# Dilated attention: the last rotary add on GpSimd split by head pair, with the score matmuls' waits rearranged to match

A Trainium2 kernel in raw Bass, reviewed for correctness before it was run.

## The reference

~~~python
import jax, jax.numpy as jnp
from jax import lax
import numpy as np
D_MODEL = 1024
BATCH = 1
SEQ = 256
DEPTH = 1
CHUNK = 64
HEAD_DIM = 64
N_HEADS_SB = 4
N_HEADS_CH = 8
CONV_CH = 256
CONV_WIDTH = 3
N_PREV_CHUNKS = 8
BAND = (N_PREV_CHUNKS + 1) * CHUNK
REL_CLIP = 128
Q_BLOCK = 128
D_SB = N_HEADS_SB * HEAD_DIM
D_CH = N_HEADS_CH * HEAD_DIM
D_MIX = D_SB + D_CH + CONV_CH
D_IN = 3 * D_SB + 3 * D_CH + 3 * CONV_CH
N_OUT_GROUPS = D_MIX // HEAD_DIM
D_FF = ((8 * D_MODEL // 3 + 255) // 256) * 256
EPS = 1e-6
def rmsnorm(x, w):
    xf = x.astype(jnp.float32)
    y = xf * lax.rsqrt(jnp.mean(xf * xf, axis=-1, keepdims=True) + EPS)
    return (y * w.astype(jnp.float32)).astype(x.dtype)
def group_rmsnorm(y, w):
    b, s, _ = y.shape
    yg = y.astype(jnp.float32).reshape(b, s, N_OUT_GROUPS, HEAD_DIM)
    yg = yg * lax.rsqrt(jnp.mean(yg * yg, axis=-1, keepdims=True) + EPS)
    return (yg.reshape(b, s, D_MIX) * w.astype(jnp.float32)).astype(y.dtype)
def to_heads(t):
    b, s, _ = t.shape
    return t.reshape(b, s, -1, HEAD_DIM).transpose(0, 2, 1, 3)
def from_heads(t):
    b, h, s, d = t.shape
    return t.transpose(0, 2, 1, 3).reshape(b, s, h * d)
def stick_breaking_attention(q, k, v):
    b, h, s, d = q.shape
    n = s // Q_BLOCK
    qb = (q.astype(jnp.float32) * (d ** -0.5)).reshape(b, h, n, Q_BLOCK, d)
    kb = k.astype(jnp.float32).reshape(b, h, n, Q_BLOCK, d)
    vb = v.astype(jnp.float32).reshape(b, h, n, Q_BLOCK, d)
    idx = jnp.arange(Q_BLOCK)
    after_mat = (idx[:, None] > idx[None, :]).astype(jnp.float32)
    diag_mask = idx[None, :] < idx[:, None]
    out = jnp.zeros((b, h, n, Q_BLOCK, d), jnp.float32)
    carry = jnp.zeros((b, h, n, Q_BLOCK), jnp.float32)
    for o in range(n):
        z = jnp.einsum('bhnqd,bhnkd->bhnqk', qb[:, :, o:], kb[:, :, :n - o])
        log_rest = jax.nn.log_sigmoid(-z)
        if o == 0:
            log_rest = jnp.where(diag_mask, log_rest, 0.0)
        after = jnp.einsum('bhnqj,js->bhnqs', log_rest, after_mat) + carry[:, :, o:, :, None]
        w = jnp.exp(jax.nn.log_sigmoid(z) + after)
        if o == 0:
            w = jnp.where(diag_mask, w, 0.0)
        out = out.at[:, :, o:].add(jnp.einsum('bhnqk,bhnkd->bhnqd', w, vb[:, :, :n - o]))
        carry = carry.at[:, :, o:].add(jnp.sum(log_rest, axis=-1))
    return out.reshape(b, h, s, d).astype(v.dtype)
def chunked_relpos_attention(q, k, v, rel_bias):
    b, h, s, d = q.shape
    nc = s // CHUNK
    pad = N_PREV_CHUNKS * CHUNK
    qc = (q.astype(jnp.float32) * (d ** -0.5)).reshape(b, h, nc, CHUNK, d)
    kpad = jnp.pad(k, ((0, 0), (0, 0), (pad, 0), (0, 0))).reshape(b, h, nc + N_PREV_CHUNKS, CHUNK, d)
    vpad = jnp.pad(v, ((0, 0), (0, 0), (pad, 0), (0, 0))).reshape(b, h, nc + N_PREV_CHUNKS, CHUNK, d)
    band_idx = jnp.arange(nc)[:, None] + jnp.arange(N_PREV_CHUNKS + 1)[None, :]
    kb = kpad[:, :, band_idx].reshape(b, h, nc, BAND, d).astype(jnp.float32)
    vb = vpad[:, :, band_idx].reshape(b, h, nc, BAND, d).astype(jnp.float32)
    scores = jnp.einsum('bhcqd,bhckd->bhcqk', qc, kb)
    p = jnp.arange(CHUNK)[:, None]
    m = jnp.arange(BAND)[None, :]
    rel = jnp.clip(N_PREV_CHUNKS * CHUNK + p - m, -REL_CLIP, REL_CLIP) + REL_CLIP
    bias = rel_bias.astype(jnp.float32)[:, rel]
    valid = jnp.repeat(band_idx >= N_PREV_CHUNKS, CHUNK, axis=1)
    scores = jnp.where(valid[None, None, :, None, :], scores + bias[None, :, None], -jnp.inf)
    probs = jax.nn.softmax(scores, axis=-1)
    out = jnp.einsum('bhcqk,bhckd->bhcqd', probs, vb)
    return out.reshape(b, h, s, d).astype(v.dtype)
def short_conv_mixer(gate_b, gate_c, xc, conv_w):
    hc = gate_c * xc
    y = lax.conv_general_dilated(
        hc, conv_w[:, None, :].astype(hc.dtype), window_strides=(1,),
        padding=[(CONV_WIDTH - 1, 0)], dimension_numbers=('NWC', 'WIO', 'NWC'),
        feature_group_count=CONV_CH)
    return gate_b * y
def swiglu(x, w_gate, w_up, w_down):
    return (jax.nn.silu(x @ w_gate) * (x @ w_up)) @ w_down
def first_inputs(seed: int = 0) -> dict:
    key = jax.random.key(seed)
    ks = jax.random.split(key, 14)
    f32 = jnp.float32
    def gain(k, n):
        return 1.0 + 0.02 * jax.random.normal(k, (DEPTH, n), f32)
    return {
        "x": jax.random.normal(ks[0], (BATCH, SEQ, D_MODEL), f32),
        "attn_norm_w": gain(ks[1], D_MODEL),
        "w_in": jax.random.normal(ks[2], (DEPTH, D_MODEL, D_IN), f32) * D_MODEL ** -0.5,
        "q_norm_w": gain(ks[3], HEAD_DIM),
        "k_norm_w": gain(ks[4], HEAD_DIM),
        "rel_bias": 0.1 * jax.random.normal(ks[5], (DEPTH, N_HEADS_CH, 2 * REL_CLIP + 1), f32),
        "conv_w": jax.random.normal(ks[6], (DEPTH, CONV_WIDTH, CONV_CH), f32) * CONV_WIDTH ** -0.5,
        "out_norm_w": gain(ks[7], D_MIX),
        "w_out": jax.random.normal(ks[8], (DEPTH, D_MIX, D_MODEL), f32) * D_MIX ** -0.5,
        "ffn_norm_w": gain(ks[9], D_MODEL),
        "w_gate": jax.random.normal(ks[10], (DEPTH, D_MODEL, D_FF), f32) * D_MODEL ** -0.5,
        "w_up": jax.random.normal(ks[11], (DEPTH, D_MODEL, D_FF), f32) * D_MODEL ** -0.5,
        "w_down": jax.random.normal(ks[12], (DEPTH, D_FF, D_MODEL), f32) * D_FF ** -0.5,
    }
def first_block(x, attn_norm_w, w_in, q_norm_w, k_norm_w, rel_bias, conv_w, out_norm_w,
              w_out, ffn_norm_w, w_gate, w_up, w_down):
    widths = [D_SB] * 3 + [D_CH] * 3 + [CONV_CH] * 3
    split_points = [int(v) for v in np.cumsum(widths)[:-1]]
    for l in range(DEPTH):
        h = rmsnorm(x, attn_norm_w[l])
        proj = h @ w_in[l]
        (q_a, k_a, v_a, q_b, k_b, v_b, g_b, g_c, x_c) = jnp.split(proj, split_points, axis=-1)
        y_sb = from_heads(stick_breaking_attention(to_heads(q_a), to_heads(k_a), to_heads(v_a)))
        qh = rmsnorm(to_heads(q_b), q_norm_w[l])
        kh = rmsnorm(to_heads(k_b), k_norm_w[l])
        y_ch = from_heads(chunked_relpos_attention(qh, kh, to_heads(v_b), rel_bias[l]))
        y_cv = short_conv_mixer(g_b, g_c, x_c, conv_w[l])
        y = group_rmsnorm(jnp.concatenate([y_sb, y_ch, y_cv], axis=-1), out_norm_w[l])
        x = x + y @ w_out[l]
        x = x + swiglu(rmsnorm(x, ffn_norm_w[l]), w_gate[l], w_up[l], w_down[l])
    return x
GMLP_WIDTH = 768
GMLP_GROUPS = 4
GMLP_GROUP_DIM = GMLP_WIDTH // GMLP_GROUPS
GMLP_CHUNK = 128
HEADS_PER_GROUP = 4
DILATED_GROUPS = ((128, 1), (512, 4), (2048, 16))
N_ATTN_GROUPS = 3
N_ATTN_HEADS = N_ATTN_GROUPS * HEADS_PER_GROUP
ATTN_WIDTH = N_ATTN_HEADS * HEAD_DIM
ATTN_OUT_WIDTH = HEADS_PER_GROUP * HEAD_DIM
ATTN_BLOCK = 128
ROPE_THETA = 500000.0
ROT_DIM = HEAD_DIM // 4
N_BRANCHES = 2
IN_WIDTH = 2 * GMLP_WIDTH + 3 * ATTN_WIDTH + N_BRANCHES * D_MODEL
D_FF_2 = 2816
def rms_norm(x, g):
    xf = x.astype(jnp.float32)
    y = xf * lax.rsqrt(jnp.mean(xf * xf, axis=-1, keepdims=True) + EPS)
    return (y * g.astype(jnp.float32)).astype(x.dtype)
def apply_partial_rope(t, cos, sin):
    half = ROT_DIM // 2
    rot = t[..., :ROT_DIM].astype(jnp.float32)
    t1, t2 = rot[..., :half], rot[..., half:]
    rotated = jnp.concatenate([t1 * cos - t2 * sin, t1 * sin + t2 * cos], axis=-1)
    return jnp.concatenate([rotated.astype(t.dtype), t[..., ROT_DIM:]], axis=-1)
def chunked_spatial_gating(z, norm_g, w_s, b_s):
    b, s, _ = z.shape
    u, v = z[..., :GMLP_WIDTH], z[..., GMLP_WIDTH:]
    v = rms_norm(v, norm_g)
    n_chunks = s // GMLP_CHUNK
    vg = v.reshape(b, n_chunks, GMLP_CHUNK, GMLP_GROUPS, GMLP_GROUP_DIM)
    causal = jnp.tril(jnp.ones((GMLP_CHUNK, GMLP_CHUNK), dtype=bool))
    w = jnp.where(causal[None], w_s, jnp.zeros_like(w_s))
    mixed = jnp.einsum('gts,bcsgd->bctgd', w, vg) + b_s.T[None, None, :, :, None]
    return u * mixed.reshape(b, s, GMLP_WIDTH)
def banded_window_attention(q, k, v, steps):
    n, l, h, dh = q.shape
    nb = -(-l // ATTN_BLOCK)
    pad = nb * ATTN_BLOCK - l
    def blocks(t):
        t = jnp.pad(t, ((0, 0), (0, pad), (0, 0), (0, 0)))
        return t.reshape(n, nb, ATTN_BLOCK, h, dh)
    def with_prev(t):
        prev = jnp.pad(t, ((0, 0), (1, 0), (0, 0), (0, 0), (0, 0)))[:, :-1]
        return jnp.concatenate([prev, t], axis=2)
    qb = blocks(q)
    kc = with_prev(blocks(k))
    vc = with_prev(blocks(v))
    scores = jnp.einsum('nbqhd,nbkhd->nbhqk', qb, kc,
                        preferred_element_type=jnp.float32) * (HEAD_DIM ** -0.5)
    qi = jnp.arange(ATTN_BLOCK)[:, None]
    ki = jnp.arange(2 * ATTN_BLOCK)[None, :]
    dist = ATTN_BLOCK + qi - ki
    band = (dist >= 0) & (dist <= steps)
    first_ok = (jnp.arange(nb)[:, None, None] > 0) | (ki[None] >= ATTN_BLOCK)
    valid = band[None] & first_ok
    scores = jnp.where(valid[None, :, None], scores, -jnp.inf)
    m = jnp.max(scores, axis=-1, keepdims=True)
    p = jnp.exp(scores - m)
    den = jnp.sum(p, axis=-1, keepdims=True)
    out = jnp.einsum('nbhqk,nbkhd->nbqhd', (p / den).astype(v.dtype), vc)
    lse = (m + jnp.log(den))[..., 0]
    lse = lse.transpose(0, 1, 3, 2).reshape(n, nb * ATTN_BLOCK, h)[:, :l]
    out = out.reshape(n, nb * ATTN_BLOCK, h, dh)[:, :l]
    return out, lse
def dilated_mixture_attention(q, k, v):
    b, s = q.shape[:2]
    outs, lses = [], []
    for g, (window, dil) in enumerate(DILATED_GROUPS):
        lo, hi = g * HEADS_PER_GROUP, (g + 1) * HEADS_PER_GROUP
        sub = s // dil
        def to_residue(t):
            t = t[:, :, lo:hi].reshape(b, sub, dil, HEADS_PER_GROUP, HEAD_DIM)
            return t.transpose(0, 2, 1, 3, 4).reshape(b * dil, sub, HEADS_PER_GROUP, HEAD_DIM)
        o, lse = banded_window_attention(to_residue(q), to_residue(k), to_residue(v), window // dil)
        o = o.reshape(b, dil, sub, HEADS_PER_GROUP, HEAD_DIM).transpose(0, 2, 1, 3, 4)
        lse = lse.reshape(b, dil, sub, HEADS_PER_GROUP).transpose(0, 2, 1, 3)
        outs.append(o.reshape(b, s, HEADS_PER_GROUP, HEAD_DIM))
        lses.append(lse.reshape(b, s, HEADS_PER_GROUP))
    o_all = jnp.stack(outs, axis=3)
    alpha = jax.nn.softmax(jnp.stack(lses, axis=-1), axis=-1)
    mixed = jnp.einsum('bshg,bshgd->bshd', alpha.astype(o_all.dtype), o_all)
    return mixed.reshape(b, s, ATTN_OUT_WIDTH)
def causal_depthwise_conv(a, w, bias):
    s = a.shape[1]
    a_pad = jnp.pad(a, ((0, 0), (CONV_WIDTH - 1, 0), (0, 0)))
    y = a_pad[:, 0:s] * w[0]
    for j in range(1, CONV_WIDTH):
        y = y + a_pad[:, j:j + s] * w[j]
    return y + bias
def second_inputs(seed: int = 0) -> dict:
    key = jax.random.key(seed)
    ks = jax.random.split(key, 16)
    f32 = jnp.float32
    nrm = lambda k, shape, scale: jax.random.normal(k, shape, f32) * scale
    return {
        "x": nrm(ks[0], (BATCH, SEQ, D_MODEL), 1.0),
        "positions": jnp.broadcast_to(jnp.arange(SEQ, dtype=jnp.int32), (BATCH, SEQ)),
        "mix_norm_g": 1.0 + nrm(ks[1], (DEPTH, D_MODEL), 0.02),
        "w_in": nrm(ks[2], (DEPTH, D_MODEL, IN_WIDTH), D_MODEL ** -0.5),
        "gmlp_norm_g": 1.0 + nrm(ks[3], (DEPTH, GMLP_WIDTH), 0.02),
        "w_spatial": nrm(ks[4], (DEPTH, GMLP_GROUPS, GMLP_CHUNK, GMLP_CHUNK), GMLP_CHUNK ** -0.5),
        "b_spatial": 1.0 + nrm(ks[5], (DEPTH, GMLP_GROUPS, GMLP_CHUNK), 0.1),
        "w_branch_a": nrm(ks[6], (DEPTH, GMLP_WIDTH, D_MODEL), GMLP_WIDTH ** -0.5),
        "w_branch_b": nrm(ks[7], (DEPTH, ATTN_OUT_WIDTH, D_MODEL), ATTN_OUT_WIDTH ** -0.5),
        "w_out": nrm(ks[8], (DEPTH, D_MODEL, D_MODEL), D_MODEL ** -0.5),
        "ffn_norm_g": 1.0 + nrm(ks[9], (DEPTH, D_MODEL), 0.02),
        "w_up": nrm(ks[10], (DEPTH, D_MODEL, 2 * D_FF_2), D_MODEL ** -0.5),
        "conv_w": nrm(ks[11], (DEPTH, CONV_WIDTH, D_FF_2), CONV_WIDTH ** -0.5),
        "conv_b": nrm(ks[12], (DEPTH, D_FF_2), 0.01),
        "w_down": nrm(ks[13], (DEPTH, D_FF_2, D_MODEL), D_FF_2 ** -0.5),
        "final_norm_g": 1.0 + nrm(ks[14], (D_MODEL,), 0.02),
    }
def second_block(x, positions, mix_norm_g, w_in, gmlp_norm_g, w_spatial, b_spatial,
              w_branch_a, w_branch_b, w_out, ffn_norm_g, w_up, conv_w, conv_b,
              w_down, final_norm_g):
    b, s, _ = x.shape
    inv_freq = ROPE_THETA ** (-jnp.arange(0, ROT_DIM, 2, dtype=jnp.float32) / ROT_DIM)
    ang = positions.astype(jnp.float32)[..., None] * inv_freq
    cos = jnp.cos(ang)[:, :, None, :]
    sin = jnp.sin(ang)[:, :, None, :]
    splits = [2 * GMLP_WIDTH, 2 * GMLP_WIDTH + ATTN_WIDTH,
              2 * GMLP_WIDTH + 2 * ATTN_WIDTH, 2 * GMLP_WIDTH + 3 * ATTN_WIDTH]
    for layer in range(DEPTH):
        h = rms_norm(x, mix_norm_g[layer])
        proj = h @ w_in[layer]
        z_a, q, k, v, gate_logits = jnp.split(proj, splits, axis=-1)
        y_a = chunked_spatial_gating(jax.nn.gelu(z_a, approximate=False),
                                     gmlp_norm_g[layer], w_spatial[layer], b_spatial[layer])
        q = apply_partial_rope(q.reshape(b, s, N_ATTN_HEADS, HEAD_DIM), cos, sin)
        k = apply_partial_rope(k.reshape(b, s, N_ATTN_HEADS, HEAD_DIM), cos, sin)
        v = v.reshape(b, s, N_ATTN_HEADS, HEAD_DIM)
        y_b = dilated_mixture_attention(q, k, v)
        gates = jax.nn.sigmoid(gate_logits.reshape(b, s, N_BRANCHES, D_MODEL))
        merged = gates[:, :, 0] * (y_a @ w_branch_a[layer]) + gates[:, :, 1] * (y_b @ w_branch_b[layer])
        x = x + merged @ w_out[layer]
        h2 = rms_norm(x, ffn_norm_g[layer])
        up = h2 @ w_up[layer]
        a, val = up[..., :D_FF_2], up[..., D_FF_2:]
        a = causal_depthwise_conv(a, conv_w[layer], conv_b[layer])
        x = x + (jax.nn.gelu(a, approximate=False) * val) @ w_down[layer]
    return rms_norm(x, final_norm_g)
def setup_inputs(seed=0):
    out = dict(first_inputs(seed))
    for name, value in second_inputs(seed + 1).items():
        if name != "x":
            out[name + "_2"] = value
    return out
def reference(
    x, attn_norm_w, w_in, q_norm_w, k_norm_w, rel_bias, conv_w, out_norm_w, w_out, ffn_norm_w,
    w_gate, w_up, w_down, positions_2, mix_norm_g_2, w_in_2, gmlp_norm_g_2, w_spatial_2,
    b_spatial_2, w_branch_a_2, w_branch_b_2, w_out_2, ffn_norm_g_2, w_up_2, conv_w_2, conv_b_2,
    w_down_2, final_norm_g_2,
):
    x = first_block(
        x, attn_norm_w, w_in, q_norm_w, k_norm_w, rel_bias, conv_w, out_norm_w, w_out,
        ffn_norm_w, w_gate, w_up, w_down,
    )
    return second_block(
        x, positions_2, mix_norm_g_2, w_in_2, gmlp_norm_g_2, w_spatial_2, b_spatial_2,
        w_branch_a_2, w_branch_b_2, w_out_2, ffn_norm_g_2, w_up_2, conv_w_2, conv_b_2, w_down_2,
        final_norm_g_2,
    )
_drawn_inputs = setup_inputs
def setup_inputs(seed=0):
    import zlib
    import numpy as np
    out = dict(_drawn_inputs(seed))
    spreads = {}
    factors = {'q_norm_w': 4.219,
     'k_norm_w': 5.337,
     'out_norm_w': 3.388,
     'ffn_norm_w': 4.665,
     'mix_norm_g_2': 7.198,
     'gmlp_norm_g_2': 27.676,
     'ffn_norm_g_2': 16.537,
     'conv_b_2': 47.222,
     'final_norm_g_2': 8.111,
     'b_spatial_2': 3.419}
    for name, (base, spread) in spreads.items():
        noise = np.random.default_rng([zlib.crc32(name.encode()), seed]).standard_normal(out[name].shape)
        drawn = base * np.exp(spread * noise) if base else spread * noise
        out[name] = __import__('jax').numpy.asarray(drawn.astype(out[name].dtype))
    for name, factor in factors.items():
        out[name] = (out[name] * factor).astype(out[name].dtype)
    return out
~~~

## The kernel before

This version passed the check below.

Parts that the change does not touch are left out, as marked.

~~~python
import concourse.bass as bass
from concourse import mybir
import numpy as np
F32 = mybir.dt.float32
F32R = mybir.dt.float32r
I32 = mybir.dt.int32
ALU = mybir.AluOpType
ACT = mybir.ActivationFunctionType
AX = mybir.AxisListType
D = 1024
FF = 2816
NF = FF // 128
KT = D // 128
EPS = 1e-6
BIG = 1.0e30
HOLD = 4
WARM = 9
LAST = 640
UNIT = 1024
XT = 264
GROUPS_1 = [(0, 512), (512, 256), (768, 512), (1280, 512), (1792, 512)]
CONV_COLS = [2560, 2816, 2688, 2944, 2304, 2432]
GROUPS_2 = [[(3072, 256), (768, 256)], [(3328, 512)], [(1024, 512)]]
QK_COLS = 1536
GATES_AHEAD = 3
MIX_ORDER = [0, 1, 2, 3, 6, 7, 4, 5]
GATE_COLS = 3840
V_ON, V_QK, V_CW, V_GG, V_C2, V_CB, V_N = 0, 8, 10, 16, 22, 88, 110
MAGIC = 1.5 * 2.0 ** 23
TWO_PI = 6.283185307179586
TP_HI = round(TWO_PI * 1024) / 1024
TP_LO = TWO_PI - TP_HI
PI_32 = 3.1415925
INV_FREQ = [1.0, 0.1939227432012558, 0.03760603070259094, 0.007292664609849453, 0.0014142135623842478,
            0.00027424818836152554, 5.3182957344688475e-05, 1.0313385246263351e-05]
TURNS = {8: -1.6105975943630455, 16: 2.3772461169130457, 24: -0.8939688666801969}
# ... lines 37 to 55 left out
def weight_units():
# ... lines 57 to 64 left out
    def ffn(gate, up, up0, down):
        for what, f in ffn_steps():
            if what == "up":
                groups(up, [(up0, 512)])
            elif what == "dn":
                units.append([(down, f, 0, D)])
            else:
# ... lines 72 to 90 left out
    for what, d in merge_steps():
        if what == "gate":
            for b in range(2):
                tiles("w_in_2", GATE_COLS + b * D + d * 128)
        elif what == "br":
            units.append([("w_branch_a_2", k, d * 128, 128) for k in range(6)]
                         + [("w_branch_b_2", k, d * 128, 128) for k in range(2)])
# ... lines 98 to 140 left out
CONV = 18
# ... lines 142 to 144 left out
GROUP_BANKS = [(0, 1), (2, 0), (1, 2)]
QK = 102
U_2 = 122
SWAP = [i + 8 if i < 8 else i - 8 if i < 16 else i for i in range(32)]
MERGE = 128
FFN_2 = 160
NU = 226
NR, NH, LA = 4, 7, 5
DL = [(p, t) for p in range(2) for t in (1, 0)]
# ... lines 154 to 167 left out
def two_block_program(nc, T, out):
# ... lines 169 to 182 left out
    M = Arena(16512)
# ... lines 184 to 201 left out
    first = at(xb_at, "first", [128, KT, XT + 512])
    last = at(xa_at, "last", [128, D])
    junk = at(xa_at + 4096, "junk", [128, D])
    gains = [M(f"gain{i}", [128, D]) for i in range(2)]
# ... lines 206 to 210 left out
    N = Arena(phase)
# ... lines 212 to 265 left out
    C = Arena(phase + 24 * 1024)
# ... lines 267 to 272 left out
    both = [at(xa_at + 2048 * i, f"both{i}", [128, 2, 256]) for i in range(2)]
    turned = [at(xa_at + 4096 + 2048 * i, f"turned{i}", [128, 2, 256]) for i in range(2)]
    kept = at(xa_at + 8192, "kept", [128, 2, 256])
    circle = at(xa_at + 10240, "circle", [128, 2, 256])
    spare = at(xa_at, "spare", [128, 2, 768])
    N = Arena(C.lo)
    qt = N("qt", [128, 6, 256])
    kt = N("kt", [128, 6, 256])
    angles = at((N.lo + 511) // 512 * 512, "angles", [128, 2, 2, 128])
    sc = [N(f"sc{i}", [128, 512]) for i in range(2)]
    pt = [N(f"pt{i}", [128, 512]) for i in range(2)]
    K = Arena(C.lo)
# ... lines 285 to 299 left out
    pb = [nc.alloc_psum_tensor(f"bank{i}", [128, 512], F32) for i in range(8)]
    def semaphore(name):
        return nc.alloc_semaphore(f"s_{name}")
    pe, act, dve, pool = [Steps(semaphore(n)) for n in ("pe", "act", "dve", "pool")]
    s_raw = [semaphore(f"raw{i}") for i in range(NR)]
    s_first = [semaphore(f"first{k}") for k in range(KT)]
    s_unit = {u: semaphore(f"unit{u}") for u in range(4, 8)}
    s_vec, s_x, s_bias, s_ws, s_bb, s_pos = [semaphore(n) for n in ("vec", "x", "bias", "ws", "bb", "pos")]
    s_row = [semaphore(f"row{i}") for i in range(2)]
    s_out = {(t, hf): semaphore(f"out{t}{hf}") for t in range(2) for hf in range(2)}
# ... lines 310 to 315 left out
    def sync(e):
# ... lines 317 to 356 left out
        c = out_cols(1, 0)
        e.dma_start(out[:, 1, c], last[:, c]).then_inc(s_out[1, 0], 16)
        w.wait_ge(s_out[0, 0], 16)
        w.wait_ge(s_out[0, 1], 16)
        w.wait_ge(s_out[1, 0], 16)
        w.wait_ge(s_out[1, 1], 16)
    def tensor(e):
# ... lines 364 to 424 left out
        def group_1(i, n):
# ... lines 426 to 429 left out
            for t in range(2):
                if i >= 2 and n == 0:
                    w.wait_ge(*act.of("group", i - 2, t))
                m = token_unit(u, width, n * (UNIT // width), (t,), xa_h, xa_l, banks)
            m.then_inc(*pe.done("free", u))
        def sb_transposes():
            w.wait_ge(*dve.of("qk", 1))
            w.wait_ge(*pool.of("ident"))
            for half_, bank in ((0, 4), (1, 5)):
# ... lines 439 to 538 left out
        def ch_probs(h):
            bank, s = 6 + h % 2, wk[h % 4]
            w.wait_ge(*act.of("ch exp", h, 0))
            if h == 0:
                w.wait_ge(*act.of("sb ln"))
            elif h == 1:
                w.wait_ge(*dve.of("sb scaled", 1))
            else:
# ... lines 547 to 550 left out
        def ch_out(n):
            b = n % 2
            if n == 2:
                w.wait_ge(*act.of("ch oT", 0))
            elif n == 3:
                w.wait_ge(*dve.of("ch y", 0))
            for k in range(2):
# ... lines 558 to 637 left out
        for k in range(KT - HOLD):
# ... lines 639 to 645 left out
                        w.wait_ge(*(act.of("ch pT", 6 + hf) if t else dve.of("ch score", 6 + hf, 0)))
                    m = out_unit(u, t, hf, lh, ll, k == 0, False)
            m.then_inc(*pe.done("free", u))
            if k == 0:
                ch_back(1)
                ch_finish(0)
            elif k == 1:
                w.wait_ge(*dve.of("cv lo"))
                w.wait_ge(*dve.of("conv", 4))
                mm(pb[0][:, :], blk_r[:, :], cv_hl[0][:, :], True, False)
                mm(pb[0][:, :], blk_r[:, :], cv_hl[1][:, :], False, True).then_inc(*pe.done("cv sums"))
            elif k == 3:
                ch_finish(1)
        held_out(1, [OUT_1 + k for k in range(HOLD, KT)], lambda i: mix_1(MIX_ORDER[HOLD + i]),
                 lambda hf: dve.of("y", 3 + 2 * hf))
        def ffn(n, x, base, s_in, s_out, up_freed):
            g = gated[n]
            xh, xl = x[:, :, 0, :], x[:, :, 1, :]
            for t in range(2):
                for i in range(4):
                    u = base + i
                    if t == 0 and i == 3:
                        norm_transposes(s_in, 1, lambda hf: dve.of("T", s_in, 0, hf))
                    w.wait_ge(*dve.of("lo", u))
                    if i == 0:
                        w.wait_ge(*up_freed(t))
                    w.wait_ge(*dve.of("T", s_in, t, i // 2))
                    m = token_unit(u, 512, 2 * i, (t,), xh, xl, (0, 1))
                    if t == 1:
                        m.then_inc(*pe.done("free", u))
                    elif i == 3:
                        m.then_inc(*pe.done("up", n))
            for what, f, u in ffn_plan(base):
                bank = gate_bank(f)
                if what == "dn" and f < NF - HOLD:
                    w.wait_ge(*dve.of("lo", u))
                    w.wait_ge(*dve.of("hl", n, f))
                    for t in range(2):
                        for hf in range(2):
                            if f == 0:
                                w.wait_ge(*dve.of("res", s_in, t, hf))
                            m = out_unit(u, t, hf, g.hh[f % 6], g.hl[f % 6], f == 0, False)
                    m.then_inc(*pe.done("free", u))
                elif what != "dn":
                    w.wait_ge(*dve.of("lo", u))
                    if f < 2:
                        w.wait_ge(*dve.of("T", s_in, 1, f))
                    elif f < 4:
                        w.wait_ge(*act.of("uf", n, f - 2))
                    elif f < 6:
                        w.wait_ge(*dve.of("gate", n, 2 * (f - 4)))
                    else:
                        w.wait_ge(*dve.of("gate", n, f - 2))
                    if what == "gu":
                        feature_pair(u, (bank, bank + 1), x,
                                     dve.of("gate", n, 2 * (f - 4) + 1) if f < 6 else dve.of("up", n, f - 2))
                        continue
                    feature_unit(u, bank, x).then_inc(*pe.done("free", u))
                    if f == 0:
                        for i in range(2):
                            w.wait_ge(*act.of("ux", n, 1))
                            for j in range(2):
                                for t in range(2):
                                    c = j * 256 + t * 128
                                    m = tr(pb[i][:, c:c + 128], g.ux[t][:, (2 * i + j) * 128:(2 * i + j) * 128 + 128])
                            m.then_inc(*pe.done("upT", n, i))
        def down(n):
            g = gated[n]
            return lambda i: (g.hh[(NF - HOLD + i) % 6], g.hl[(NF - HOLD + i) % 6], dve.of("hl", n, NF - HOLD + i))
        ffn(1, xa, FFN_1, 1, 2, lambda t: dve.of("conv", 5) if t else act.of("cv ln"))
        held_out(2, range(FFN_1 + 62, FFN_1 + 66), down(1),
                 lambda hf: dve.of("up", 1, NF - 2) if hf else dve.of("gate", 1, NF - 2))
        def group_2(i, n, ts=(0, 1)):
            banks = GROUP_BANKS[i]
            u = GROUP_2[i] + n
            w.wait_ge(*dve.of("lo", u))
            for t in ts:
                if n == 0 and i == 1:
                    w.wait_ge(*(act.of("group 2", 0, 0) if t else dve.of("T", 2, 1, 0)))
                elif n == 0 and i == 2:
                    w.wait_ge(*(act.of("group 2", 1, 0) if t else act.of("group 2", 0, 1)))
                elif n == 0:
                    w.wait_ge(*(dve.of("up", 1, NF - 1) if t else dve.of("gate", 1, NF - 1)))
                if i == 0:
                    w.wait_ge(*dve.of("T", 2, t, n // 2))
                m = token_unit(u, 512, 2 * n, (t,), xb_h, xb_l, banks, i == 1)
            if ts != (0,):
                m.then_inc(*pe.done("free", u))
        def angle_transposes():
            w.wait_ge(*pool.of("angles by token"))
            w.wait_ge(*dve.of("res", 2, 0, 0))
            for j in range(2):
                for t in range(2):
                    o = j * 256 + t * 128
                    m = tr(pb[4][:, o:o + 128], angles[:, t, j, :])
            m.then_inc(*pe.done("circle"))
        def qk_pair(j):
            u = QK + 2 * j
            w.wait_ge(*dve.of("lo", u))
            if j < 2:
                w.wait_ge(*dve.of("res", 2, 1 - j, 1))
                w.wait_ge(*act.of("circle"))
                second = dve.of("res", 2, 1 - j, 1)
            else:
                w.wait_ge(*dve.of("qk", j - 2, 0))
                second = dve.of("qk", j - 2, 1)
            feature_pair(u, qk_banks(j), xb, second)
        def dl_scores(m):
            p, t = DL[m]
            if m == 0:
                w.wait_ge(*pool.of("turn", 5))
            for g in range(3):
                c = slice((0, 256, 384)[g], (256, 384, 512)[g])
                keys = slice(0, 256) if g == 0 else slice(t * 128, t * 128 + 128)
                for i in range(2):
                    r = slice(64 * i, 64 * i + 64)
                    if g == 0 and m > 0:
                        w.wait_ge(*dve.of("dl score", m - 1, i))
                    x = mm(pb[4 + 2 * i][:, c], qt[r, 2 * g + p, t * 128:t * 128 + 128], kt[r, 2 * g + p, keys], True, True)
                    if g == 2:
                        x.then_inc(*pe.done("dl score", m, i))
        def dl_probs(m):
            for i in range(2):
                bank = 5 + 2 * i
                w.wait_ge(*dve.of("dl prob", m, i))
                if m > 0:
                    w.wait_ge(*(dve.of("dl pT", m - 1, 1) if i else act.of("dl pT", m - 1, 0)))
                for b in range(4):
                    c = slice(b * 128, b * 128 + 128)
                    x = tr(pb[bank][:, c], sc[i][:, c])
                x.then_inc(*pe.done("dl T", m, i))
        def dl_out(m):
            p, t = DL[m]
            for b, (g, k) in enumerate(((0, 0), (0, 1), (1, t), (2, t))):
                for i in range(2):
                    w.wait_ge(*(dve.of("dl pT", m, 1) if i else act.of("dl pT", m, 0)))
                    c = (4 * g + 2 * p + i) * 64
                    x = mm(pb[3][64 * i:64 * i + 64, p * 256 + t * 128:p * 256 + t * 128 + 128], vtok[:, k, c:c + 64],
                           pt[i][:, b * 128:b * 128 + 128], b == 0, b == 3)
            x.then_inc(*pe.done("dl out", m))
        def token_mix_split(c):
            bank = 4 + c // 2
            w.wait_ge(*dve.of("dl score", 3, c // 4))
            for t in range(2):
                o = (c % 2) * 256 + t * 128
                for j in range(2):
                    c0 = c * 128 + 64 * j
                    mm(pb[bank][64 * j:64 * j + 64, o:o + 128], zv[:, t, c0:c0 + 64], ws[:, c0 // 192, :], True, True)
        def token_mix(i, cs):
            bank = 4 + i
            w.wait_ge(*(act.of("dl pT", 3, 0) if i == 1 else dve.of("dl score", 3, i // 2)))
            for c in cs:
                for t in range(2):
                    o = (c % 2) * 256 + t * 128
                    m = mm(pb[bank][:, o:o + 128], zv[:, t, c * 128:c * 128 + 128], ws[:, c * 128 // 192, :], True, True)
            m.then_inc(*pe.done("mixed", i))
        def u_unit(c, freed):
            w.wait_ge(*dve.of("lo", U_2 + c))
            w.wait_ge(*freed)
            feature_unit(U_2 + c, c % 3, xb).then_inc(*pe.done("free", U_2 + c))
        def u_pair(c, freed, second_free):
            w.wait_ge(*dve.of("lo", U_2 + c))
            w.wait_ge(*freed)
            feature_pair(U_2 + c, (c % 3, (c + 1) % 3), xb, second_free)
        for n in range(4):
            if n == 3:
                norm_transposes(2, 1, lambda hf: dve.of("T", 2, 0, hf))
                angle_transposes()
            group_2(0, n, (0,))
        for n in range(4):
            group_2(0, n, (1,))
        for j in range(6):
            qk_pair(j)
        group_2(1, 0)
        group_2(1, 1)
        dl_scores(0)
        group_2(1, 2)
        group_2(1, 3)
        dl_probs(0)
        dl_scores(1)
        group_2(2, 0)
        group_2(2, 1)
        group_2(2, 2)
        w.wait_ge(*act.of("group 2", 1, 1))
        w.wait_ge(*dve.of("T", 2, 1, 1))
        dl_out(0)
        dl_scores(2)
        dl_probs(1)
        group_2(2, 3)
        u_pair(0, act.of("group 2", 1, 1), act.of("group 2", 2, 0))
        dl_out(1)
        dl_scores(3)
        dl_probs(2)
        u_pair(2, act.of("group 2", 2, 1), dve.of("u", 0))
        dl_out(2)
        dl_probs(3)
        u_unit(4, dve.of("u", 1))
        dl_out(3)
        w.wait_ge(*pool.of("ws"))
        w.wait_ge(*dve.of("v norm", 1))
        token_mix_split(1)
        token_mix_split(4)
        token_mix(0, (0,))
        token_mix(1, (2, 3))
        token_mix(2, (5,))
        u_unit(5, dve.of("u", 2))
        for what, d, u in merge_plan():
            if what == "gate":
                w.wait_ge(*dve.of("lo", u))
                w.wait_ge(*(dve.of("gate sum", d - 1, 0) if d else dve.of("u", 3)))
                feature_pair(u, (0, 1), xb, dve.of("gate sum", d - 1, 1) if d else dve.of("u", 4))
            elif what == "br":
                h, l = whi[u % NH], wlo[u % NH]
                w.wait_ge(*dve.of("lo", u))
                w.wait_ge(*dve.of("token lo", 2))
                for k in range(KT):
                    b = k // 6
                    if k in (0, 6):
                        if d > 0:
                            w.wait_ge(*dve.of("branch", d - 1, b))
                        else:
                            w.wait_ge(*(dve.of("dl lo") if b else dve.of("u", 5)))
                    mm(pb[2 + b][:, :], h[:, k * 128:k * 128 + 128], flat(xa[:, k, :, :]), k in (0, 6), False)
                for k in range(KT):
                    m = mm(pb[2 + k // 6][:, 0:256], l[:, k * 128:k * 128 + 128], xa[:, k, 0, :], False, k in (5, 7))
                m.then_inc(*pe.done("free", u))
            elif d < KT - HOLD:
                w.wait_ge(*dve.of("lo", u))
                w.wait_ge(*dve.of("m lo", d))
# ... lines 875 to 893 left out
        for n, (bank, c0, c1) in enumerate(((6, 0, 512), (7, 512, 768), (0, 768, 1024))):
            for i in range(HOLD):
                u = FFN_2 + 62 + i
                lh, ll, ready = left(i)
                if n == 2 and i == 0:
                    w.wait_ge(*dve.of("gate", 2, NF - 1))
                m = mm3(pb[bank][:, 0:c1 - c0], lh[:, 128:256], ll[:, 128:256], whi[u % NH][:, c0:c1], wlo[u % NH][:, c0:c1],
                        n == 2 and i == 0, i == HOLD - 1)
            m.then_inc(*pe.done("end", n))
    def scalar(e):
# ... lines 904 to 1084 left out
        def squares(s, t):
            for hf in range(2):
                c = half_cols(hf)
                w.wait_ge(*dve.of("res", s, t, hf))
                if t == 1:
                    w.wait_ge(*pe.of("nT", s, 0, hf))
                elif s > 1:
                    w.wait_ge(*pe.of("nT", s - 1, 1, hf))
                op(xn[:, c], xres[:, t, c], ACT.Square, scale=1.0 / 32,
# ... lines 1094 to 1111 left out
        def ffn(n, base):
            g = gated[n]
            def high(f):
# ... lines 1115 to 1117 left out
                copy(g.hh[f % 6][:, :], g.hx[f % 2][:, :]).then_inc(*act.done("hh", n, f))
                if n == 1 and f == 12:
                    w.wait_ge(*pool.of("angles"))
                    for j, a in ((0, ang[:, 1, :]), (1, ang[:, 0, :])):
# ... lines 1122 to 1140 left out
            for what, f, u in ffn_plan(base):
# ... lines 1142 to 1153 left out
                if f == 4:
                    gated_2(3)
                    high(3)
                elif what == "g":
                    if f >= 2:
                        gated_2(f - 2)
# ... lines 1160 to 1198 left out
        def qk_high(j, h):
            w.wait_ge(*pe.of("free", QK + 2 * j + h))
            if j > 1:
                w.wait_ge(*pool.of("turn", j - 2))
            scaled = {"scale": -0.125} if j < 3 else {}
            copy(both[j % 2][:, h, :], pb[qk_banks(j)[h]][:, 256:512], **scaled).then_inc(*act.done("qk", j, h))
        def token_gelu(i):
            pair = flat(uT[:, 2 * i:2 * i + 2, :])
# ... lines 1207 to 1267 left out
        for what, d, u in merge_plan():
            if what == "gate":
                for b in range(2):
                    hi_to(u + b + LA)
                    if b == 0 and d == 1:
                        token_high(2)
                    if b == 0 and 1 <= d <= GATES_AHEAD:
                        squash(d - 1)
                    w.wait_ge(*pe.of("free", u + b))
# ... lines 1277 to 1279 left out
                    if (d, b) == (0, 0):
                        token_high(1)
            elif what == "br":
                hi_to(u + LA)
                if d + GATES_AHEAD < KT:
# ... lines 1285 to 1293 left out
                copy(mh[d % 6][:, :], mx[d % 2][:, :]).then_inc(*act.done("mh", d))
            elif d < KT - HOLD:
                hi_to(u + LA)
        norm(3, MERGE + 28, xb)
# ... lines 1298 to 1312 left out
        w.wait_ge(*pool.of("rstd", 4, 1))
        copy(last[:, LAST:D], last[:, LAST:D], scale=rstd[:, 1:2]).then_inc(*act.done("end", 1, 1))
        w.wait_ge(*act.of("end", 1, 1))
        c = out_cols(1, 1)
        e.dma_start(out[:, 1, c], last[:, c]).then_inc(s_out[1, 1], 16)
    def vector(e):
        w = Waits(e)
# ... lines 1320 to 1393 left out
        for t in range(2):
            w.wait_ge(*act.of("group", 0, t))
            ts(qa[:, t, :], qa[:, t, :], rstd[:, t:t + 1], None, ALU.mult).then_inc(*dve.done("qk", t))
        lo_to(10)
        for t in range(2):
# ... lines 1399 to 1572 left out
        def ffn(n, base):
# ... lines 1574 to 1591 left out
            for what, f, u in ffn_plan(base):
# ... lines 1593 to 1603 left out
                if f == 4:
                    product(3)
                elif what == "g":
                    if f >= 2:
                        product(f - 2)
# ... lines 1609 to 1645 left out
        def qk_join(j, h):
            x, bank = both[j % 2][:, h, :], qk_banks(j)[h]
            if j < 3:
                w.wait_ge(*act.of("qk", j, h))
                m = stt(x, pb[bank][:, 0:256], -0.125, x, ALU.mult, ALU.add)
            else:
                m = join(x, bank, act.of("qk", j, h))
            m.then_inc(*dve.done("qk", j, h))
        def qk_turn(j):
            x = flat(turned[j % 2][:, :, :])
            if j > 1:
                w.wait_ge(*pool.of("turn", j - 2))
            w.wait_ge(*dve.now())
            e.stream_shuffle(x, flat(both[j % 2][:, :, :]), SWAP).then_inc(*dve.done())
            w.wait_ge(*act.of("circle"))
            w.wait_ge(*dve.now())
            tt(turned[j % 2][:, :, :], turned[j % 2][:, :, :], circle[:, 1, :].unsqueeze(1).broadcast_to([128, 2, 256]),
               ALU.mult).then_inc(*dve.done("sine", j))
        def token_read(i):
# ... lines 1665 to 1721 left out
        for what, d, u in merge_plan():
            if what == "gate":
                for b in range(2):
                    lo_to(u + b + LA)
                    if (d, b) == (0, 1):
                        token_low(1)
                        token_product(2)
                    elif (d, b) == (1, 0):
                        token_low(2)
                    join(sg[d % 4][:, 256 * b:256 * b + 256], b, act.of("gate sum", d, b)).then_inc(*dve.done("gate sum", d, b))
            elif what == "br":
                x = mx[d % 2][:, :]
                lo_to(u + LA)
# ... lines 1735 to 1742 left out
                low(ml[d % 6][:, :], x, mh[d % 6][:, :]).then_inc(*dve.done("m lo", d))
            elif d < KT - HOLD:
                lo_to(u + LA)
        norm(3, MERGE + 28, 0, 2, xb)
# ... lines 1747 to 1755 left out
        for n, (bank, c0, c1) in enumerate(((6, 0, 512), (7, 512, 768), (0, 768, 1024))):
# ... lines 1757 to 1760 left out
            if n == 2:
                w.wait_ge(*pool.of("most"))
                e.tensor_tensor_reduce(junk[:, c], xres[:, 1, c], xres[:, 1, c], 1.0 / D, ss[:, 5:6], ALU.mult, ALU.add,
                                       mean[:, 1:2]).then_inc(*dve.done("total"))
            tt(last[:, c], xres[:, 1, c], gain[:, c], ALU.mult).then_inc(*dve.done("end weighted", 1, n))
        w.wait_ge(*dve.now())
        w.wait_ge(*pool.of("rstd", 4, 1))
        ts(last[:, 0:LAST], last[:, 0:LAST], rstd[:, 1:2], None, ALU.mult).then_inc(*dve.done("end", 1, 0))
    def gpsimd(e):
        w = Waits(e)
# ... lines 1771 to 1820 left out
            inv_sqrt(st[:, g, 8:16], st[:, g, 0:8], 8).then_inc(*pool.done("ch root", g))
        def root(s, t):
            w.wait_ge(*act.of("sq", s, t, 1))
            ts(mean[:, t:t + 1], ss[:, 2 * t:2 * t + 1], ss[:, 2 * t + 1:2 * t + 2], EPS, ALU.add, ALU.add).then_inc(*pool.done())
            w.wait_ge(*pool.now())
            inv_sqrt(rstd[:, t:t + 1], mean[:, t:t + 1], 1).then_inc(*pool.done("rstd", s, t))
        root(1, 0)
        root(1, 1)
        w.wait_ge(s_ws, 16)
        w.wait_ge(*act.of("xn", 1))
        w.wait_ge(*dve.of("norm", 1, 1, 1))
        select(ws[:, :, :], [[0, 4], [1, 128]], ALU.is_ge, 0.0, 0, -1).then_inc(*pool.done("ws"))
        e.iota(dist_i[:, :], [[-1, 128]], base=0, channel_multiplier=1).then_inc(*pool.done())
        w.wait_ge(*pool.now())
        e.tensor_copy(dist[:, :], dist_i[:, :]).then_inc(*pool.done("dist"))
        e.memset(dmask[:, :, 0:2, :], 0.0).then_inc(*pool.done())
        for i, step in ((2, 2.0), (3, 8.0)):
            w.wait_ge(*(pool.of("dist") if i == 2 else pool.now()))
            ts(rnd[:, :], dist[:, :], 1.0 / step, MAGIC, ALU.mult, ALU.add).then_inc(*pool.done())
            w.wait_ge(*pool.now())
            ts(rnd[:, :], rnd[:, :], MAGIC, step, ALU.subtract, ALU.mult).then_inc(*pool.done())
            w.wait_ge(*pool.now())
            tt(rnd[:, :], rnd[:, :], dist[:, :], ALU.subtract).then_inc(*pool.done())
            w.wait_ge(*pool.now())
            ts(rnd[:, :], rnd[:, :], 0.0, -BIG, ALU.is_equal, ALU.mult).then_inc(*pool.done())
            w.wait_ge(*pool.now())
            for t in range(2):
                ts(dmask[:, t, i, :], rnd[:, :], BIG, None, ALU.add).then_inc(*pool.done())
        for t in range(2):
            for b in range(2):
                w.wait_ge(*pool.now())
                select(dmask[:, t, b, :], [[-1, 128]], ALU.is_ge, BIG, t - 128 * b, 2).then_inc(*pool.done())
                w.wait_ge(*pool.now())
                select(dmask[:, t, b, :], [[1, 128]], ALU.is_ge, BIG, 128 - t + 128 * b, -2).then_inc(*pool.done())
            w.wait_ge(*pool.now())
            select(dmask[:, t, 2:4, :], [[0, 2], [-1, 128]], ALU.is_ge, BIG, 0, 1).then_inc(
                *(pool.done("dmask") if t else pool.done()))
        r_, c_, h1, h0, m1, m0, big, small, n_, x_ = [ang[:, i, :] for i in range(10)]
        posf = ang[:, 10, 0:2]
        def step(o, a, s1, s2, op0, op1=None):
            w.wait_ge(*pool.now())
            ts(o, a, s1, s2, op0, op1).then_inc(*pool.done())
        def plus(o, a, b, op=ALU.add):
            w.wait_ge(*pool.now())
            tt(o, a, b, op).then_inc(*pool.done())
        def nearest(o, a, scale):
            step(o, a, scale, MAGIC, ALU.mult, ALU.add)
            step(o, o, MAGIC, None, ALU.subtract)
        def take(o, a, n, c):
            step(x_, n, -c, None, ALU.mult)
            plus(o, a, x_)
        w.wait_ge(s_pos, 16)
        e.tensor_copy(posf, pos_i[:, :]).then_inc(*pool.done())
        for i in range(8):
            step(r_[:, 2 * i:2 * i + 2], posf, float(INV_FREQ[i]), None, ALU.mult)
        nearest(h1, r_, 2.0 ** -16)
        take(c_, r_, h1, 65536.0)
        nearest(m1, c_, 1.0 / 256)
        take(m0, c_, m1, 256.0)
        step(h0, h1, 1.0, None, ALU.mult)
        nearest(h1, h0, 1.0 / 256)
        take(h0, h0, h1, 256.0)
        parts = ((m1, 8), (h0, 16), (h1, 24))
        step(big, m1, 0.0, None, ALU.mult)
        step(small, m1, 0.0, None, ALU.mult)
        for b, v in parts:
            hi, lo = split_angle(v)
            take(big, big, b, -hi)
            take(small, small, b, -lo)
        nearest(n_, big, 1.0 / TWO_PI)
        take(big, big, n_, TP_HI)
        take(small, small, n_, TP_LO)
        nearest(n_, m0, 1.0 / TWO_PI)
        take(m0, m0, n_, TP_HI)
        take(m0, m0, n_, TP_LO)
        plus(big, big, small)
        plus(r_, big, m0)
        nearest(n_, r_, 1.0 / TWO_PI)
        take(r_, r_, n_, TP_HI)
        take(r_, r_, n_, TP_LO)
        step(r_, r_, PI_32, -PI_32, ALU.min, ALU.max)
        step(c_, r_, 0.0, None, ALU.max)
        step(x_, r_, 0.0, None, ALU.min)
        plus(c_, x_, c_, ALU.subtract)
        w.wait_ge(*pool.now())
        ts(c_, c_, TWO_PI / 4, None, ALU.add).then_inc(*pool.done("angles"))
        e.memset(angles[:, :, 0, :], 1.0).then_inc(*pool.done())
        e.memset(angles[:, :, 1, :], 0.0).then_inc(*pool.done())
        w.wait_ge(*act.of("rope", 1))
        w.wait_ge(*pool.now())
        for t in range(2):
            cos, sin = [rope[:, t, j, :].unsqueeze(1).broadcast_to([128, 2, 8]) for j in range(2)]
            for i in range(2):
                o = slice(8 * i, 8 * i + 8)
                e.tensor_copy(by64(angles[:, t, 0, :])[:, :, o], cos).then_inc(*pool.done())
                m = ts(by64(angles[:, t, 1, :])[:, :, o], sin, 2.0 * i - 1.0, None, ALU.mult)
                m.then_inc(*(pool.done("angles by token") if t and i else pool.done()))
        root(2, 0)
        root(2, 1)
        for j in range(6):
            i = j % 3
            w.wait_ge(*act.of("circle"))
            w.wait_ge(*dve.of("qk", j, 1))
            w.wait_ge(*pool.now())
            tt(kept[:, :, :], both[j % 2][:, :, :], circle[:, 0, :].unsqueeze(1).broadcast_to([128, 2, 256]),
               ALU.mult).then_inc(*pool.done())
            w.wait_ge(*dve.of("sine", j))
            w.wait_ge(*pool.now())
            if j == 3:
                tt(kt[:, 0:2, :], kept[:, :, :], turned[1][:, :, :], ALU.add).then_inc(*pool.done("turn", j))
            else:
                dst = (qt if j < 3 else kt)[:, 2 * i:2 * i + 2, :]
                tt(dst.rearrange("p c (a i) -> p c a i", a=2), kept[:, :, :].rearrange("p c (i a) -> p c a i", a=2),
                   turned[j % 2][:, :, :].rearrange("p c (i a) -> p c a i", a=2), ALU.add).then_inc(*pool.done("turn", j))
        w.wait_ge(*act.of("v square", 1))
        ts(vst[:, 2:4], vst[:, 0:2], EPS, None, ALU.add).then_inc(*pool.done())
        w.wait_ge(*pool.now())
        inv_sqrt(vst[:, 4:6], vst[:, 2:4], 2).then_inc(*pool.done("v root"))
        root(3, 0)
        root(3, 1)
        root(4, 0)
        w.wait_ge(*act.of("sq", 4, 1, 1))
        ts(ss[:, 5:6], ss[:, 2:3], ss[:, 3:4], EPS, ALU.add, ALU.add).then_inc(*pool.done("most"))
        w.wait_ge(*dve.of("total"))
        inv_sqrt(rstd[:, 1:2], mean[:, 1:2], 1).then_inc(*pool.done("rstd", 4, 1))
    for program in (sync, tensor, scalar, vector, gpsimd):
        program(Count())
    for steps in (pe, act, dve, pool):
        steps.count, steps.counted = 0, True
    with nc.Block() as block:
        @block.sync
        def _(e):
            sync(e)
        @block.tensor
        def _(e):
            tensor(e)
        @block.scalar
        def _(e):
            scalar(e)
        @block.vector
        def _(e):
            vector(e)
        @block.gpsimd
        def _(e):
            gpsimd(e)
def host_layout(I):
    def tiles(v):
        return v.reshape(-1, 128).T
    units = weight_units()
    w = np.empty((len(units) // 2, 128, 2, UNIT), np.float32)
    for u, pieces in enumerate(units):
        c = 0
        for name, k, c0, n in pieces:
            m = I[name][0]
            w[u // 2, :, u % 2, c:c + n] = m[k * 128:k * 128 + 128, c0:c0 + n]
            c += n
    x = I["x"][0]
    i, j = np.arange(128)[:, None], np.arange(256)[None, :]
    rel = np.minimum(128 + i - j, 128) + 128
    taps1 = I["conv_w"][0].reshape(3, 2, 128).transpose(2, 1, 0).reshape(128, 6)
    taps2 = I["conv_w_2"][0].reshape(3, NF, 128).transpose(2, 1, 0).reshape(128, 3 * NF)
    qk = np.stack([np.tile(I[n][0], 2) for n in ("q_norm_w", "k_norm_w")], axis=1)
    first = np.zeros((KT, 128, XT + 512), np.float32)
    first[:, :, 0:256] = x.reshape(256, KT, 128).transpose(1, 2, 0)
    first[:, :, 256] = I["attn_norm_w"][0].reshape(KT, 128)
    first[:, :, XT:] = w[0:2].reshape(2, 128, 4, 512).transpose(0, 2, 1, 3).reshape(KT, 128, 512)
    vec = np.concatenate([tiles(I["out_norm_w"][0]), qk, taps1,
                          tiles(I["gmlp_norm_g_2"][0]), taps2, tiles(I["conv_b_2"][0])], axis=1)
    return {
        "first": first,
        "w": w[2:].reshape(len(units) // 2 - 2, 128, 2 * UNIT),
        "vec": vec,
        "x": x.reshape(2, 128, D).transpose(1, 0, 2),
        "bias": I["rel_bias"][0][:, rel].transpose(1, 0, 2),
        "ffn_norm_w": I["ffn_norm_w"],
        "mix_norm_g_2": I["mix_norm_g_2"],
        "ffn_norm_g_2": I["ffn_norm_g_2"],
        "final_norm_g_2": I["final_norm_g_2"].reshape(1, D),
        "ws": I["w_spatial_2"][0].transpose(2, 0, 1),
        "bb": np.repeat(I["b_spatial_2"][0], 192, axis=0).reshape(6, 128, 128).transpose(1, 0, 2),
        "pos": I["positions_2"].reshape(2, 128).T,
    }
def kernel(**inputs):
    import concourse.bacc as _bacc
    from concourse.bass_utils import run_bass_kernel_spmd as _run
    nc = _bacc.Bacc("TRN2", target_bir_lowering=False, num_devices=1)
    laid = host_layout({n: np.asarray(a) for n, a in inputs.items()})
    arrays, args = {}, {}
    for n, a in laid.items():
        a = np.ascontiguousarray(a)
        arrays[f"in_{n}_dram"] = a
        args[n] = nc.dram_tensor(f"in_{n}_dram", a.shape, mybir.dt.from_np(a.dtype), kind="ExternalInput").ap()
    out = nc.dram_tensor("out_0_dram", (128, 2, D), F32, kind="ExternalOutput").ap()
    two_block_program(nc, args, out)
    got = _run(nc, [arrays], core_ids=[0]).results[0]["out_0_dram"]
    return np.ascontiguousarray(got.transpose(1, 0, 2)).reshape(1, 256, D)
~~~

## The change

The score matmuls of the dilated attention used to wait for the whole sixth rotary step on GpSimd before the first of them could start. The groups 0 and 1 scores need only rotary steps 0, 1, 3 and 4, so TensorE now starts them once step 4 is done and the PSUM bank of the last q/k pair is free. The final add, which fills `kt[:, 4:6, :]`, becomes two adds of one 128-row slice each. The group 2 scores of head pair `p` wait only for their own slice.

~~~diff
--- before.py
+++ after.py
@@ -752,10 +752,13 @@
             feature_pair(u, qk_banks(j), xb, second)
         def dl_scores(m):
             p, t = DL[m]
             if m == 0:
-                w.wait_ge(*pool.of("turn", 5))
+                w.wait_ge(*pool.of("turn", 4))
+                w.wait_ge(*dve.of("qk", 5, 0))
             for g in range(3):
+                if g == 2 and t == 1:
+                    w.wait_ge(*pool.of("last turn", p))
                 c = slice((0, 256, 384)[g], (256, 384, 512)[g])
                 keys = slice(0, 256) if g == 0 else slice(t * 128, t * 128 + 128)
                 for i in range(2):
                     r = slice(64 * i, 64 * i + 64)
@@ -1927,8 +1930,12 @@
             w.wait_ge(*dve.of("sine", j))
             w.wait_ge(*pool.now())
             if j == 3:
                 tt(kt[:, 0:2, :], kept[:, :, :], turned[1][:, :, :], ALU.add).then_inc(*pool.done("turn", j))
+            elif j == 5:
+                for p in range(2):
+                    tt(kt[:, 4 + p, :].rearrange("p (a i) -> p a i", a=2), kept[:, p, :].rearrange("p (i a) -> p a i", a=2),
+                       turned[1][:, p, :].rearrange("p (i a) -> p a i", a=2), ALU.add).then_inc(*pool.done("last turn", p))
             else:
                 dst = (qt if j < 3 else kt)[:, 2 * i:2 * i + 2, :]
                 tt(dst.rearrange("p c (a i) -> p c a i", a=2), kept[:, :, :].rearrange("p c (i a) -> p c a i", a=2),
                    turned[j % 2][:, :, :].rearrange("p c (i a) -> p c a i", a=2), ALU.add).then_inc(*pool.done("turn", j))
~~~

## The check

The check is the build for the chip, then a run in the instruction-level simulator with its race detector on. The run must end, and the outputs must be finite and agree with the reference within bounds. The ways it can end:

A. it passes
B. a data race: two accesses to the same memory (SBUF, PSUM or DRAM) that nothing orders, a PSUM bank conflict among them
C. a semaphore race: a wait that different increments can meet, or an increment or clear that is not ordered with a wait and can change what the wait sees
D. deadlock or hang: instructions wait on each other for ever, whether the build finds the cycle, the simulator stops, or the run times out
E. NaN or inf turns up in an output or on the way
F. wrong values: finite, but they differ from the reference by more than the check allows
G. a read of memory that was never written or still holds another tile's data, or an access out of bounds
H. the build refuses the kernel: no space, an operand or instruction that the hardware rules do not allow, or a check of the builder such as low-precision accumulation
I. the chip stops the program with an error

## The review, before the run

**What the old wait carried.** `pool.of("turn", 5)` ordered three things for TensorE. It covered every write of `qt` and `kt`, the release of banks 4 and 6 by the q/k joins, and, for later engines, the end of all reads of `both`, `turned` and `kept`. Each needs a replacement.

**Data in qt and kt.** `DL` is (0,1), (0,0), (1,1), (1,0).
- Group 0 reads slot `p` of `qt` and `kt`, written by turns 0 and 3. Group 1 reads slot `2+p`, written by turns 1 and 4. `w.wait_ge(*pool.of("turn", 4))` covers all four, because the pool semaphore is one running count.
- Group 2 reads `qt` slot `4+p` (turn 2) and `kt` slot `4+p`. The guard `if g == 2 and t == 1` fires at m=0 with p=0 and at m=2 with p=1. Trips m=1 and m=3 follow in TensorE order with the same `p`, so they are covered.
- While GpSimd writes `kt[:, 5, :]`, TensorE reads only slots 0 to 4. These are disjoint byte ranges.

**PSUM banks 4 and 6.** This place deserves the least trust, because `qk_banks` is not shown.
- `angle_transposes` writes bank 4 after `dve.of("res", 2, 0, 0)`. `qk_pair` waits on `res 2, 1-j, 1` for j<2 and on pair j-2 afterwards. Even pairs therefore look like (6, 7) and odd pairs like (4, 5).
- Bank 6 is then last read by pair 4. Turn 4 follows `dve.of("qk", j, 1)` for j=4, so that bank is free.
- Bank 4 is the first bank of pair 5. The new `dve.of("qk", 5, 0)` covers VectorE's read, and through `join(..., act.of("qk", j, h))` ScalarE's read.
- If the parity were the other way round, the two waits would still cover both banks. A swapped pair such as (5, 4) would be a collision under the bank × quadrant rule of the Trainium skill's "PSUM — Partial Sum Buffer".
- Bank 5 may still be under read by join (5,1) while bank 4 is written, but it is a different bank. `dl_probs(0)` writes bank 5 only after `dve.of("dl prob", 0, 0)`. That lies behind `dl score` 0, hence behind `last turn` 0, hence behind qk (5,1).

**Scratch reuse.** `spare` covers 6144 bytes at `xa_at`: `both[0]`, `both[1]` and `turned[0]`.
- The last reads of `both[1]` are the `stream_shuffle` and the `kept` multiply of j=5, which both precede `last turn` 0. `turned[0]` is last read at turn 4. Any user ordered after `dl score` 0 remains safe.
- `turned[1]` and `kept` are now read until `last turn` 1. They occupy the slots of `xa[:, 3]` and `xa[:, 4]`. The token products that plausibly refill them follow the mixing matmuls, which TensorE issues after m=2 has waited for that step.

**GpSimd.** `w.wait_ge(*pool.now())` stands before the branch, so both adds see a finished `kept`. Neither add reads the other's output, and they write different slices, so no wait is needed between them. Consecutive pool instructions without a wait already exist in the `dmask` and `angles` code.

**Counts and names.** Each add increments once under its own key. The counting pass runs the new code too, so later values shift consistently. Visible uses of `turn, j - 2` reach only turn 3. A left-out use of `"turn", 5` would now lack its name. None is visible, and the other `turn` users shown do not need it.

**Deadlock.** `last turn` depends on qk (5,1) and sine 5, whose matmuls are issued before `dl_scores(0)`. The old wait needed the same, so there is no new cycle.

**Shapes and numerics.** `"p (a i) -> p a i"` and `"p (i a) -> p a i"` on [128, 256] both give [128, 2, 128]. This is the old four-dimensional view with the slot index fixed. `turned[1]` equals `turned[5 % 2]`, and 4+p equals 2·2+p. The arithmetic is identical, and both halves are written before they are read.

Chances: A 0.89, B 0.05, C 0.01, D 0.01, E 0.005, F 0.01, G 0.005, H 0.02, I 0.00.
Forecast: A

## The result

The version passed the check. It also gave the right result on a Trainium2 chip.

## An earlier try

An earlier version of this change failed with a data race:

~~~text
PsumBankConflict: PSUM bank conflict (core 0): PE WRITE(bank4) and the earlier Activation READ(bank4) both use PSUM bank 4, partitions 0-31, and nothing orders them: the earlier instruction is Activation instruction #346 and engine PE is only synchronized with Activation instructions through #344. Two engines may not access one 2048-byte PSUM bank within the same 32-partition quadrant at the same time, reads included and whether or not their bytes overlap (here partitions 0-127 on Activation and 0-127 on PE): the bank is one single-ported RAM per partition and the hardware does not arbitrate. On trn2 the NEFF runs to completion and NRT reports TRAINIUM_NC_ERROR_TYPE_PSUM_COLLISION (NRT_EXEC_COMPLETED_WITH_ERR, code 1004), a colliding read can return corrupted data and a colliding Activation or DVE write is mostly dropped; measured for every pairing of a PE write, an Activation read or write and a DVE read or write in one block, clean across quadrants and across banks. Order the two with a semaphore wait, or put them on different banks. (neuron-cc's scheduler fences such pairs, in a pass concourse does not run; Tile serializes the accesses to each PSUM bank.)
[cut]
~~~

From that version to this one:

~~~diff
--- before.py
+++ after.py
@@ -748,18 +748,19 @@
                 second = dve.of("res", 2, 1 - j, 1)
             else:
                 w.wait_ge(*dve.of("qk", j - 2, 0))
                 second = dve.of("qk", j - 2, 1)
             feature_pair(u, qk_banks(j), xb, second)
         def dl_scores(m):
             p, t = DL[m]
             if m == 0:
                 w.wait_ge(*pool.of("turn", 4))
+                w.wait_ge(*dve.of("qk", 5, 0))
             for g in range(3):
                 if g == 2 and t == 1:
                     w.wait_ge(*pool.of("last turn", p))
                 c = slice((0, 256, 384)[g], (256, 384, 512)[g])
                 keys = slice(0, 256) if g == 0 else slice(t * 128, t * 128 + 128)
                 for i in range(2):
                     r = slice(64 * i, 64 * i + 64)
                     if g == 0 and m > 0:
                         w.wait_ge(*dve.of("dl score", m - 1, i))
~~~

## Why

The old `pool.of("turn", 5)` ordered two kinds of thing for TensorE: the contents of `qt` and `kt`, and the release of PSUM banks 4 and 6. The change replaces both orders, and the earlier try shows what happens when the release of bank 4 is left out.

**Bank 4, the riskiest place.** `dl_scores` writes `pb[4 + 2 * i]`, so banks 4 and 6. In the earlier try TensorE waited only for `pool.of("turn", 4)` before the group 0 and 1 scores. That step stands behind `dve.of("qk", j, 1)` for j=4 and says nothing about pair 5.

The detector reported `PE WRITE(bank4) and the earlier Activation READ(bank4)` with nothing ordering them. ScalarE's read for a q/k pair is in `qk_high`, from columns `256:512`, while group 0 writes columns `0:256`. Disjoint columns do not help, because the rule is per bank and quadrant.

The only difference between the two versions is `w.wait_ge(*dve.of("qk", 5, 0))`, and it cures the report. The wait works for two readers at once. It follows VectorE's own read of the bank in `join`, and `join` is given `act.of("qk", j, h)`, so ScalarE's read comes first too; the body of `join` is left out, but the report on ScalarE's read went away with this wait. Waiting on `act.of("qk", 5, 0)` instead would have left VectorE's read unordered (not run).

**Bank 6.** Turn 4 on GpSimd follows both joins of pair 4, which by the visible waits is the last to use bank 6. The passing run shows bank 6 ordered, though not which of the two waits does it. The earlier failure, whose printed report names bank 4, does not speak about bank 6.

**Banks 5 and 7.** They are written by `dl_probs(0)`, which TensorE issues after the group 2 matmuls of m=0. Those have already waited for `pool.of("last turn", 0)`, and GpSimd reached that step only after `dve.of("qk", j, 1)` for j=5. Bank 5, of pair 5, and bank 7, of pair 4, whose joins GpSimd awaited one step earlier, are therefore free by TensorE's own program order.

**The slices of `kt`.** `DL` is (0,1), (0,0), (1,1), (1,0), so `t == 1` marks the first trip of each `p`. The guard `if g == 2 and t == 1:` waits for `last turn` 0 at m=0 and for `last turn` 1 at m=2. The other two trips come later in the same program with the same `p`. With `t == 0` in the guard, m=0 could read `kt[:, 4, 128:256]` before its add (not run).

Groups 0 and 1 read slots `p` and `2 + p`, filled by turns 0, 1, 3 and 4. The group 2 slots of `qt` come from turn 2. None of these comes after turn 4 on GpSimd.

**Weaker guarantee for other engines.** `dl score` at m=0 now proves only the first of the two adds. The second still reads `kept[:, 1, :]` and `turned[1][:, 1, :]` until `last turn` 1, which TensorE awaits at m=2. `spare` covers 6144 bytes from `xa_at`; `turned[1]` starts at 6144 and `kept` at 8192, so `spare` touches neither. Later writes through `xa` are in lines left out; the clean run is what shows them ordered.

**Numbers.** The two adds use the old view with the slot index fixed, so each element has the same operands. `w.wait_ge(*pool.now())` stands before the branch, so `kept` is complete for both. Neither add reads the other's output.

**Not settled.** The report's instruction numbers are not tied to source lines here, so that its Activation read belongs to pair 5 is inferred from the code and the cure. No figure shows whether the change saves time.

## On a chip

A simulator pass alone leaves timing open: by the Trainium skill's "GPSIMD Engine Reference", the eight cores are not held together between consecutive Pool instructions, so the two unseparated adds must not depend on each other across cores; neither reads what the other writes, and they write different slices. That last point rests on the code, and the run on a Trainium2 chip also gave the right result.

## The review in hindsight

The forecast was right. The deciding step was "The new `dve.of("qk", 5, 0)` covers VectorE's read, and through `join(..., act.of("qk", j, h))` ScalarE's read." The earlier try shows that this one wait carries the whole difference. The review also named the bank release as the place that deserves the least trust, and inferred from the visible waits that bank 4 belongs to pair 5, with `qk_banks` left out.

One argument took a longer road than needed. For bank 5 it went through `dve.of("dl prob", 0, 0)`, whose VectorE side is left out. TensorE's own wait for `last turn` 0, earlier in its program than `dl_probs(0)`, closes banks 5 and 7 directly. The claim about token products refilling `turned[1]` and `kept` was called plausible only; the passing run shows whatever reuses those bytes to be ordered, but the printed lines do not show by which route.

## What to carry to other kernels

When a wait is moved to an earlier step or split, list everything the old one ordered, including PSUM banks released by engines further up the chain, and not only the data its name suggests. For each bank the early work writes, find the last access, read or write, by each other engine and a wait that reaches it. Disjoint columns of one bank do not excuse a missing order, as the detector's message in the earlier try states. Check also which later users now receive a weaker promise from signals behind the split wait.
